# A change to a kernel

A Trainium2 kernel in Tile for eight cores. Each change is traced through the code before it is run; then its result is given, and at the end why.

## The inputs

From the reference program:

~~~python
D_MODEL = 1024
BATCH = 1
SEQ = 512
DEPTH = 1
CHUNK = 64
MEM_LEN = 256
HEAD_DIM = 64
SB_HEADS = 8
SB_WIDTH = SB_HEADS * HEAD_DIM
POOL_WINDOWS = (2, 4, 8, 16)
POOL_GROUPS = 4
POOL_GROUP_DIM = 64
POOL_WIDTH = POOL_GROUPS * POOL_GROUP_DIM
X_HEADS = 4
X_WIDTH = X_HEADS * HEAD_DIM
N_BRANCH = 3
IN_COLS = 3 * SB_WIDTH + POOL_WIDTH + X_WIDTH + N_BRANCH * D_MODEL
Q_BLOCK = 128
N_GROUPS = 4
EXPERTS_PER_GROUP = 4
N_EXPERTS = N_GROUPS * EXPERTS_PER_GROUP
TOP_K = 2
EXPERT_FF = 512
EPS = 1e-6
kernel_name = "stickbreak_pool_memxattn_hiermoe_trunk"
_drawn_inputs = setup_float32
def setup_float32(seed: int = 0) -> dict:
    key = jax.random.key(0)
    ks = jax.random.split(key, 24)
    f = jnp.float32
    L, D = DEPTH, D_MODEL
    def nrm(k, shape, fan_in):
        return jax.random.normal(k, shape, f) * (fan_in ** -0.5)
    def gain(k, shape):
        return 1.0 + 0.02 * jax.random.normal(k, shape, f)
    return {
        "x": jax.random.normal(ks[0], (BATCH, SEQ, D), f),
        "mem": jax.random.normal(ks[1], (BATCH, MEM_LEN, D), f),
        "norm_mix": gain(ks[2], (L, D)),
        "norm_mem": gain(ks[3], (L, D)),
        "w_in": nrm(ks[4], (L, D, IN_COLS), D),
        "w_pool": nrm(ks[5], (L, POOL_GROUPS, POOL_GROUP_DIM, POOL_GROUP_DIM), POOL_GROUP_DIM),
        "pool_scale": gain(ks[6], (L, POOL_WIDTH)),
        "w_kv_mem": nrm(ks[7], (L, D, 2 * X_WIDTH), D),
        "w_up_sb": nrm(ks[8], (L, SB_WIDTH, D), SB_WIDTH),
        "w_up_pool": nrm(ks[9], (L, POOL_WIDTH, D), POOL_WIDTH),
        "w_up_x": nrm(ks[10], (L, X_WIDTH, D), X_WIDTH),
        "w_out": nrm(ks[11], (L, D, D), D),
        "norm_ffn": gain(ks[12], (L, D)),
        "w_group": nrm(ks[13], (L, D, N_GROUPS), D),
        "b_group": 0.01 * jax.random.normal(ks[14], (L, N_GROUPS), f),
        "w_router": nrm(ks[15], (L, D, N_EXPERTS), D),
        "b_router": 0.01 * jax.random.normal(ks[16], (L, N_EXPERTS), f),
        "w_gate": nrm(ks[17], (L, N_EXPERTS, D, EXPERT_FF), D),
        "w_up": nrm(ks[18], (L, N_EXPERTS, D, EXPERT_FF), D),
        "w_down": nrm(ks[19], (L, N_EXPERTS, EXPERT_FF, D), EXPERT_FF),
        "norm_final": gain(ks[20], (D,)),
    }
def setup_float32(seed=0):
    import zlib
    import numpy as np
    out = dict(_drawn_inputs(seed))
    spreads = {}
    factors = {'norm_mix': 2.848,
     'norm_mem': 8.0,
     'pool_scale': 11.289,
     'b_group': 35.248,
     'b_router': 52.688,
     'norm_final': 8.689,
     'norm_ffn': 8.0}
    for name, (base, spread) in spreads.items():
        noise = np.random.default_rng([zlib.crc32(name.encode()), seed]).standard_normal(out[name].shape)
        drawn = base * np.exp(spread * noise) if base else spread * noise
        out[name] = __import__('jax').numpy.asarray(drawn.astype(out[name].dtype))
    for name, factor in factors.items():
        out[name] = (out[name] * factor).astype(out[name].dtype)
    return out
def setup_inputs():
    return {k: jnp.asarray(v).astype(jnp.bfloat16) for k, v in setup_float32(0).items()}
~~~

## The kernel

This version passes the check below. Parts that the changes do not touch are left out, as marked.

~~~python
import numpy as np
import ml_dtypes
import concourse.bass as bass
from concourse import mybir
from concourse.libnrt import PhysicalAddress, get_dma_mask_from_physical, logical_to_physical_core_id
F16 = mybir.dt.float16
BF = mybir.dt.bfloat16
F32 = mybir.dt.float32
AF = mybir.ActivationFunctionType
OP = mybir.AluOpType
AX = mybir.AxisListType
ET = mybir.EngineType
EPS = 1e-6
D = 1024
CAP = 128
def input_shard_spec():
    e = (None, ("core_a", "core_b", "hbm"), None, None)
    return {"w_gate": e, "w_up": e, "w_down": e}
def _consts(nc):
    i = np.arange(128)
    eye = np.eye(128, dtype=np.float32)
    tri = (i[:, None] >= i[None, :]).astype(np.float32)
    strict = (i[:, None] < i[None, :]).astype(np.float32)
    j = i % 64
    before = ((i[:, None] < j[None, :]) & (i[:, None] < 64)).astype(np.float32)
    iota1 = np.broadcast_to(i[None, :] + 1, (128, 128)).astype(np.float32)
    halves = (j[:, None] == j[None, :]).astype(np.float32)
    cbf = np.concatenate([eye, before, np.ones((128, 128)), iota1], 1).astype(ml_dtypes.bfloat16)
    c16 = np.concatenate([-tri, -np.ones((128, 128)), strict, eye, (strict - 1) * 60000], 1).astype(np.float16)
    c32 = np.concatenate([eye, halves], 1).astype(np.float32)
    band = np.zeros((8, 128, 304), np.float16)
    t, q = np.arange(128)[:, None], np.arange(144)[None, :]
    for c in range(8):
        w = 2 << (c // 2)
        inside = (q - t >= 0) & (q - t < w)
        own = (q == t).astype(np.float64)
        band[c, :, :144] = inside / w - own
        first = inside / np.minimum(q + 1.0, w) - own
        hi = first.astype(np.float16)
        band[c, :, 144:288] = hi
        band[c, :, 288:304] = (first - hi.astype(np.float64))[:, :16]
    return (nc.inline_tensor(cbf, "c_bf"), nc.inline_tensor(c16, "c_16"),
            nc.inline_tensor(c32, "c_32"), nc.inline_tensor(band, "c_band"))
def peer(arm, src, dst):
    a, b = (logical_to_physical_core_id(arm.logical - arm.logical % 8 + r, arm.node_id_4) for r in (src, dst))
    to = PhysicalAddress.from_phys(b, node_id=arm.node_id_4)
    return to, get_dma_mask_from_physical(a, b)
def kernel(tc, ins, outs):
    nc = tc.nc
    x, mem, out = ins["x"][0], ins["mem"][0], outs[0][0]
    w_in = ins["w_in"][0]
    pe, act, dve, pool, sp = nc.tensor, nc.scalar, nc.vector, nc.gpsimd, nc.sync
    d_bf, d_16, d_32, d_band = _consts(nc)
    with tc.sbuf_pool(name="sb", bufs=1) as sb, tc.sbuf_pool(name="wk", bufs=3) as wk, \
            tc.psum_pool(name="ps", bufs=8) as pp:
        def T(shape, dt, name, **kw):
            return sb.tile(shape, dt, name=name, **kw)
        def W(shape, dt, name, **kw):
            return wk.tile(shape, dt, name=name, tag=kw.pop("tag", name), **kw)
        def P(name, shape=(128, 512), dt=F32):
            return pp.tile(list(shape), dt, name=name, tag="bank")
        LNEXP = "natural_log_exp_and_others"
        act.preload_act_table_set(LNEXP)
        kp = "(k p) c -> p k c"
        pid = sp.partition_id()
# ... lines 66 to 75 left out
        act.dma_start(out=c16[:], in_=d_16[:, :])
        ident, before, onesb, iota1 = (cbf[:, k * 128:(k + 1) * 128] for k in range(4))
        ntri, nones, strict, ident16, negm = (c16[:, k * 128:(k + 1) * 128] for k in range(5))
        identf, halves = c32[:, 0:128], c32[:, 128:256]
        wqk = T([128, 8, 2, 64], BF, "wqk")
        wvu = T([128, 8, 96], BF, "wvu")
        wqx = T([128, 8, 64], BF, "wqx")
        wg = T([128, 8, 384], BF, "wg")
        for s in range(2):
            sp.dma_start(out=wqk[:, :, s, :], in_=w_in[:, bass.ds(pid * 64 + s * 512, 64)].rearrange(kp, p=128))
        sp.dma_start(out=wvu[:, :, 0:64], in_=w_in[:, bass.ds(pid * 64 + 1024, 64)].rearrange(kp, p=128))
        sp.dma_start(out=wvu[:, :, 64:96], in_=w_in[:, bass.ds(pid * 32 + 1536, 32)].rearrange(kp, p=128))
# ... lines 88 to 105 left out
        sp.dma_start(out=wpool[:], in_=ins["w_pool"][0].rearrange("g (s p) o -> p (g s) o", p=32))
        wsb = T([128, 4, D], BF, "wsb")
        wxm = T([128, 2, D], BF, "wxm")
        w_sb = ins["w_up_sb"][0].rearrange(kp, p=128)
        sp.dma_start(out=wsb[:, 0:2, :], in_=w_sb[:, 0:2, :])
        sp.dma_start(out=rows[32:40, :], in_=ins["norm_ffn"][0].rearrange("(k p) -> k p", p=128))
        sp.dma_start(out=wsb[:, 2:4, :], in_=w_sb[:, 2:4, :])
        sp.dma_start(out=rows[40:42, :], in_=ins["pool_scale"][0].rearrange("(k p) -> k p", p=128))
        sp.dma_start(out=wxm[:], in_=ins["w_up_x"][0].rearrange(kp, p=128))
        wo = T([128, 8, D], BF, "wo")
        wo_v = ins["w_out"][0].rearrange(kp, p=128)
        xres = T([128, 512], BF, "xres")
# ... lines 118 to 122 left out
        eu = T([128, 2, 8, 512], BF, "eu")
        ed = T([128, 2, 4, D], BF, "ed")
        def half_row(tile, src, h):
            return tile[64 * h:64 * h + 64, :], src[512 * h:512 * h + 512].partition_broadcast(64)
        small = [(c32[:], d_32[:, :]), (cbf[:, 128:512], d_bf[:, 128:512])]
        small += [(xres[64 * h:64 * h + 64, :], x[bass.ds(pid * 64, 64), 512 * h:512 * h + 512]) for h in range(2)]
# ... lines 129 to 132 left out
        for n in range(4):
            sp.dma_start(out=wo[:, 2 * n:2 * n + 2, :], in_=wo_v[:, 2 * n:2 * n + 2, :])
            sp.dma_start(out=small[2 * n][0], in_=small[2 * n][1])
            sp.dma_start(out=small[2 * n + 1][0], in_=small[2 * n + 1][1])
        for o, i in small[8:10]:
            sp.dma_start(out=o, in_=i)
        def load_up(e, t, w, after=None):
            for s in range(2):
                ks = slice(4 * s, 4 * s + 4)
                held(sp.dma_start(out=t[:, e, ks], in_=ins[w][0, e].rearrange(kp, p=128)[:, ks]), after)
        def load_down(e, after=None):
            for s in range(2):
                ks = slice(2 * s, 2 * s + 2)
                held(sp.dma_start(out=ed[:, e, ks], in_=ins["w_down"][0, e].rearrange(kp, p=128)[:, ks]), after)
        def held(dma, after):
            if after is not None:
                tc.add_manual_dep(dma.ins, after.ins.name,
                                  mybir.DependencyInfo(mybir.DependencyClass.Sync, mybir.DependencyReason.DATA),
                                  reason="leave the DMA rings to the exchange")
        load_up(0, eg, "w_gate")
        epsc = T([128, 1], F32, "epsc")
# ... lines 154 to 159 left out
        dve.memset(onesf[:], 1.0)
        def warm(n, m=128):
            wp = P("wp", (128, 512))
            for _ in range(n):
                pe.matmul(wp[0:m, :], lhsT=zz[:, 0:m], rhs=zz[:], start=True, stop=True)
        gc = T([128, 32], F32, "gc")
        gcq = T([128, 8, 2], F32, "gcq")
        def column_gains(row, n, lo):
            gps = P("gps", (128, 32), BF)
            pe.transpose(gps[:, 0:n], rows[row:row + n, :], ident[row:row + n, row:row + n])
            dve.tensor_copy(gc[:, lo:lo + n], gps[:, 0:n])
        def gains(lo, sh):
            return gc[:, lo:lo + 8].unsqueeze(2).to_broadcast([128, 8, sh])
        d_all = T([32, 8, 2, 64], F16, "d_all")
        o_sb = T([128, 8, 64], F16, "o_sb")
        o_xa = T([128, 8, 64], F16, "o_xa")
        g_all = T([128, 8, 3, 64], F32, "g_all")
        h_all = T([128, 8, 512], BF, "h_all")
        q_all = T([128, 8, 2], F32, "q_all")
        r_all = [T([128, 8, n], BF, f"r_all{u}") for u, n in enumerate((256, 128, 128))]
        f_all = h_all
        shared = [d_all, o_sb, o_xa, g_all, h_all, q_all] + r_all
        with tc.collective(replica_groups=[list(range(8))], shared_outs=[s[:] for s in shared], sems=13) as cc, \
                tc.manual_schedule(engines={ET.PE, ET.Activation, ET.DVE, ET.Pool, ET.SP}):
            sems = list(cc.sems)
            def exchange(dst, src, acquire, n=1, **kw):
                s = sems.pop(0)
                inc = 0
                if n == 1:
                    dst, src = [dst], [src]
                for a, b in zip(dst, src):
                    inc += cc.remote_dma_broadcast_einops(a, b, remote_sem=s, **kw)
                cc.wait_inc(s, inc, acquire=[acquire])
            class Norm:
                def __init__(self, tiles, nm):
                    n = len(tiles)
                    self.tiles, self.n, self.nm = tiles, n, nm
                    self.T = T([128, 8, n * 128], BF, f"T_{nm}")
                    self.ssq = T([128, n], F32, f"ssq_{nm}")
                    self.rst = T([128, n], F32, f"rst_{nm}")
                    self.rr = T([128, n * 128], F32, f"rr_{nm}")
                def transpose(self, t):
                    tp = P("tp", (128, 8, 128), BF)
                    for k in range(8):
                        pe.transpose(tp[:, k, :], self.tiles[t][:, k * 128:(k + 1) * 128], ident)
                    dve.tensor_copy(self.T[:, :, t * 128:(t + 1) * 128], tp[:])
                def square(self, t):
                    junk = W([128, D], BF, "junk", tag="f")
                    act.activation(junk[:], self.tiles[t][:], AF.Square, accum_out=self.ssq[:, t:t + 1])
                def rstd(self):
                    act.activation(self.rst[:], self.ssq[:], AF.Ln, scale=1.0 / D, bias=epsc[:])
                    act.activation(self.rst[:], self.rst[:], AF.Exp, scale=-0.5)
                def spread(self):
                    n = self.n
                    rp = P(f"rp_{self.nm}", (128, n * 128))
                    dg = W([128, n, 128], F32, "dg", tag="f")
                    dve.tensor_tensor(dg[:], ident.unsqueeze(1).to_broadcast([128, n, 128]),
                                      self.rst[:].unsqueeze(2).to_broadcast([128, n, 128]), OP.mult)
                    pe.matmul(rp[:], lhsT=onesf[:], rhs=dg[:].rearrange("p n c -> p (n c)"), start=True, stop=True)
                    self.rp = rp
            X, M = Norm(xs, "x"), Norm(ms, "m")
# ... lines 221 to 241 left out
            pool.tensor_tensor(wvu16[:, :, 96:128], wu32[:], wvu16[:, :, 64:96], OP.subtract)
            def split(w, g, nm):
                w32 = T([128, 8, 64], F32, "w32" + nm, tag="x1" if g else "pT")
                w2 = T([128, 8, 128], F16, nm)
                pool.tensor_tensor(w32[:], w[:], gains(g, 64), OP.mult)
                pool.tensor_copy(w2[:, :, 0:64], w32[:])
                pool.tensor_tensor(w2[:, :, 64:128], w32[:], w2[:, :, 0:64], OP.subtract)
                return w2
# ... lines 250 to 262 left out
            vup = P("vup", (128, 4, 128))
            def project_vu(ts):
                for t in ts:
                    for k in range(8):
                        pe.matmul(vup[:, t, :], lhsT=xT[:, k, t * 128:(t + 1) * 128], rhs=wvu16[:, k, :],
                                  start=(k == 0), stop=(k == 7))
# ... lines 269 to 290 left out
            wg16 = T([128, 8, 384], F16, "wg16")
            def scale_gates(ks):
                for k in ks:
                    dve.tensor_scalar(wg16[:, k, :], wg[:, k, :], gc[:, k:k + 1], None, OP.mult)
            def gate_logits(s):
                gp = P("gp")
                for k in range(8):
                    pe.matmul(gp[:], lhsT=wg16[:, k, 128 * s:128 * s + 128], rhs=xT[:, k, :], start=(k == 0), stop=(k == 7))
                return gp
            def gate_scale(s, gp):
                dve.tensor_tensor(gt[:, s].rearrange("p s t -> p (s t)"), gp[:], rr[:], OP.mult)
            def gate_tanh(s):
                gs_ = gt[:, s].rearrange("p s t -> p (s t)")
                act.activation(gs_, gs_, AF.Tanh, scale=0.5)
# ... lines 305 to 347 left out
            dve.tensor_tensor(kn[:], kxp[:], rrm[:], OP.mult)
            act.copy(kx1[0:64, :], kn[0:64, :])
            act.copy(kx1[64:128, :], kn[0:64, :])
            dve.tensor_tensor(qn[:], qxp[:], rr[:], OP.mult)
            act.copy(qx1[:], qn[:])
            pool.tensor_copy(kx2[0:64, :], kx1[0:64, :])
            pool.tensor_copy(qx2[64:128, :], qx1[0:64, :])
            dve.tensor_tensor(kt[64:128, :], kn[0:64, :], kx1[0:64, :], OP.subtract)
            dve.tensor_tensor(kx2[64:128, :], kt[64:128, :], kn[64:128, :], OP.add)
            dve.tensor_tensor(v16[:], vup[:, :, 0:64], rstb, OP.mult)
            dve.tensor_tensor(un[:], vup[:, :, 64:128], rstb, OP.mult)
            dve.tensor_tensor(vx[:], vxp[:], rstm[:].unsqueeze(2).to_broadcast([128, 2, 32]), OP.mult)
            dve.tensor_tensor(qx2[0:64, :], qn[0:64, :], qx1[0:64, :], OP.subtract)
            pool.tensor_tensor(u32[:], un[:, :, 0:32], un[:, :, 32:64], OP.add)
            pool.tensor_copy(uh[:], u32[:])
            pool.tensor_tensor(ul[:], u32[:], uh[:], OP.subtract)
            for jb in range(4):
                n = 512 - 128 * jb
                cp = zps[jb]
                pe.matmul(cp[:, :128], lhsT=ident16, rhs=negm, start=False, stop=False, skip_group_check=True)
                pe.matmul(cp[:, :n], lhsT=ntri, rhs=sps[jb][:], start=False, stop=(jb == 3), skip_group_check=True)
                for kb in range(jb + 1, 4):
                    pe.matmul(cp[:, (kb - jb) * 128:n], lhsT=nones, rhs=sps[kb][:], start=False, stop=(kb == 3),
                              skip_group_check=True)
                a = T([128, n], F16, f"a{jb}")
                act.activation(a[:], cp[:, :n], AF.Exp)
                aa.append(a)
            gate_scale(0, gp0)
            nmx = T([128, 4], F32, "nmx")
            sme = T([128, 4], F32, "sme")
            scp, p16s = [], []
            for t2 in range(2):
                sp_ = P("scp", (128, 2, 256))
                for u in range(2):
                    sl = slice((2 * t2 + u) * 128, (2 * t2 + u + 1) * 128)
                    pe.matmul(sp_[:, u, :], lhsT=qx1[:, sl], rhs=kx1[:], start=True, stop=False)
                    pe.matmul(sp_[:, u, :], lhsT=qx2[:, sl], rhs=kx2[:], start=False, stop=True)
                n2 = nmx[:, 2 * t2:2 * t2 + 2]
                dve.tensor_reduce(n2, sp_[:], AX.X, OP.max, negate=True)
                dve.tensor_scalar(n2, n2, 0.125, None, OP.mult)
                scp.append(sp_)
            avp = P("avp")
            for jb in range(4):
                pe.matmul(avp[0:64, jb * 128:], lhsT=v16[:, jb, :], rhs=aa[jb][:], start=(jb == 0), stop=(jb == 3))
            act.copy(osb[:], avp[0:64, :].rearrange("p (s t) -> p s t", t=64))
            exchange(o_sb[0:64], osb[:], o_sb[0:64], rearrange="R p S t -> S p R t")
            for t in range(4):
                p32 = W([128, 256], F32, "p32", tag="p32", bufs=2)
                p16 = W([128, 256], F16, "p16", bufs=4)
                act.activation(p32[:], scp[t // 2][:, t % 2, :], AF.Exp, scale=0.125, bias=nmx[:, t:t + 1], accum_out=sme[:, t:t + 1])
                dve.reciprocal(sme[:, t:t + 1], sme[:, t:t + 1])
                dve.tensor_scalar(p16[:], p32[:], sme[:, t:t + 1], None, OP.mult)
                p16s.append(p16)
            gate_tanh(0)
            gp1 = gate_logits(1)
            dp = P("dp")
            first = True
            for src in (uh, ul):
                for t in range(4):
                    n = min(144, 512 - 128 * t)
                    b = band[:, 144:144 + n] if t == 0 else band[:, 0:n]
                    pe.matmul(dp[0:32, t * 128:t * 128 + n], lhsT=src[:, t, :], rhs=b, start=first, stop=False,
                              skip_group_check=True)
                    first = False
            pe.matmul(dp[0:32, 0:16], lhsT=uh[:, 0, :], rhs=band[:, 288:304], start=False, stop=True, skip_group_check=True)
            d2 = T([32, 8, 2, 64], F16, "d2")
            dpv = dp[0:32, :].rearrange("p (s t) -> p s t", t=64)
            act.copy(d2[:, :, 0, :], dpv)
            dve.tensor_tensor(d2[:, :, 1, :], dpv, d2[:, :, 0, :], OP.subtract)
            exchange(d_all[:], d2[:], d_all[:], rearrange="R p S l t -> S p R l t")
            gate_scale(1, gp1)
            gate_tanh(1)
            exchange(g_all[:, :, 0:2], gt[:, 0:2], g_all[:, :, 0:2], rearrange="R p b S t -> S p R b t")
            ptp = [P("ptp", (128, 512), F16) for _ in range(2)]
            for t in range(4):
                for m in range(2):
                    pe.transpose(ptp[m][:, t * 128:(t + 1) * 128], p16s[t][:, m * 128:(m + 1) * 128], ident16)
            pT = T([128, 2, 512], F16, "pT")
            act.copy(pT[:, 0, :], ptp[0][:])
            dve.tensor_copy(pT[:, 1, :], ptp[1][:])
            gp2 = gate_logits(2)
# ... lines 429 to 433 left out
            dve.tensor_copy(oxa[:], xap[0:32, :].rearrange("p (s t) -> p s t", t=64))
            exchange(g_all[:, :, 2], gt[:, 2], g_all[:, :, 2], rearrange="R p S t -> S p R t")
            exchange(o_xa[0:32], oxa[:], o_xa[0:32], rearrange="R p S t -> S p R t")
            act.preload_act_table_set(LNEXP)
            column_gains(32, 10, 16)
            gwr = T([128, 8, 20], F32, "gwr")
# ... lines 440 to 451 left out
            for k in range(2):
                dve.tensor_scalar(pl32[:, k, :], plp[:, k, :], gc[:, 24 + k:25 + k], None, OP.mult)
            dve.tensor_copy(plh[:], pl32[:])
            dve.tensor_tensor(pll[:], pl32[:], plh[:], OP.subtract)
            upl = P("upl", (128, 8, 64))
            for m in range(8):
# ... lines 458 to 462 left out
            x1p = P("x1p")
            pe.matmul(x1p[:], lhsT=ident, rhs=xres[:], start=True, stop=False, skip_group_check=True)
            usb = P("usb", (128, 8, 64))
            ux = P("ux", (128, 8, 64))
# ... lines 467 to 471 left out
            dve.tensor_copy(o_sb[64:128, 0:8:2, :], o_sb[0:64, 1:8:2, :])
            act.copy(o_xa[32:64, 0:8:4, :], o_xa[0:32, 1:8:4, :])
            pool.tensor_copy(o_xa[64:96, 0:8:4, :], o_xa[0:32, 2:8:4, :])
            dve.tensor_copy(o_xa[96:128, 0:8:4, :], o_xa[0:32, 3:8:4, :])
            dve.scalar_tensor_tensor(t1[:], gv[:, 8:16], 1.0, upl[:], OP.add, OP.mult)
            for mm in range(2):
                msl = slice(4 * mm, 4 * mm + 4)
                for w, n, o, src in ((wsb, 4, usb, o_sb), (wxm, 2, ux, o_xa)):
                    for m in range(4 * mm, 4 * mm + 4):
                        for r in range(n):
                            pe.matmul(o[:, m, :], lhsT=w[:, r, m * 128:(m + 1) * 128], rhs=src[:, r * (8 // n), :],
                                      start=(r == 0), stop=(r == n - 1))
                dve.scalar_tensor_tensor(t0[:, msl], gv[:, 4 * mm:4 * mm + 4], 1.0, usb[:, msl], OP.add, OP.mult)
                dve.tensor_tensor(t0[:, msl], t0[:, msl], t1[:, msl], OP.add)
                last_gate = dve.scalar_tensor_tensor(t2_[:, msl], gv[:, 16 + 4 * mm:20 + 4 * mm], 1.0, ux[:, msl], OP.add, OP.mult)
                dve.tensor_tensor(t0[:, msl], t0[:, msl], t2_[:, msl], OP.add)
                act.activation(mh[:, msl], t0[:, msl], AF.Copy, scale=0.5)
                if mm == 0:
                    load_up(0, eu, "w_up", last_gate)
                    load_up(1, eg, "w_gate", last_gate)
            for k in range(8):
                for h in range(2):
                    pe.matmul(x1p[64 * h:64 * h + 64, :], lhsT=mh[:, k, :], rhs=wo[:, k, 512 * h:512 * h + 512],
                              start=False, stop=(k == 7), skip_group_check=True)
            x1 = T([128, 512], F32, "x1")
            def row_rstd(src, nm):
                junk = W([128, 512], F32, "junkf", tag="f")
                sq = T([128, 1], F32, f"sq_{nm}")
                act.activation(junk[:], src, AF.Square, accum_out=sq[:])
                return sq
            def rstd_of(sq, nm):
                sqp = P(f"sqp_{nm}", (128, 1))
                pe.matmul(sqp[:], lhsT=halves, rhs=sq[:], start=True, stop=True)
                r = T([128, 1], F32, f"r_{nm}")
                act.activation(r[:], sqp[:], AF.Ln, scale=1.0 / D, bias=epsc[:])
                act.activation(r[:], r[:], AF.Exp, scale=-0.5)
                return r
            sq1 = row_rstd(x1p[:], "1")
            dve.tensor_copy(x1[:], x1p[:])
            xtp = P("xtp")
            for j in range(4):
                pe.transpose(xtp[:, j * 128:(j + 1) * 128], x1[:, j * 128:(j + 1) * 128], identf)
            x1T = T([128, 4, 2, 64], F32, "x1T", tag="xs3")
            r1 = rstd_of(sq1, "1")
            dve.tensor_copy(x1T[:].rearrange("p j h t -> p (j h t)"), xtp[:])
            h2 = T([128, 512], BF, "h2", tag="qx1")
            dve.scalar_tensor_tensor(h2[:], x1[:], r1[:], g2b[:], OP.mult, OP.mult)
            exchange(h_all[:], h2[:], h_all[:], repeat="R p f -> S p R f")
            lgp = P("lgp", (64, 20))
            for j in range(4):
                for h in range(2):
                    pe.matmul(lgp[:], lhsT=x1T[:, j, h, :], rhs=gwr[:, 4 * h + j, :], start=(j + h == 0), stop=(j + h == 4))
            lg = T([64, 20], F32, "lg")
            dve.scalar_tensor_tensor(lg[:], lgp[:], r1[0:64, :], brow[:], OP.mult, OP.add)
            gmx = T([64, 1], F32, "gmx")
            ngm = T([64, 1], F32, "ngm")
            dve.tensor_reduce(gmx[:], lg[:, 0:4], AX.X, OP.max)
            ng = T([64, 4], F32, "ng")
            dve.tensor_scalar(ng[:], lg[:, 0:4], gmx[:], -1e30, OP.is_lt, OP.mult)
            elm = T([64, 4, 4], F32, "elm")
            dve.tensor_tensor(elm[:], lg[:, 4:20].rearrange("p (g e) -> p g e", g=4), ng[:].unsqueeze(2).to_broadcast([64, 4, 4]), OP.add)
            elf = elm[:].rearrange("p g e -> p (g e)")
            dve.tensor_scalar(ngm[:], gmx[:], -1.0, None, OP.mult)
            gex = T([64, 4], F32, "gex")
            gsm = T([64, 1], F32, "gsm")
            act.activation(gex[:], lg[:, 0:4], AF.Exp, bias=ngm[:], accum_out=gsm[:])
            top = T([64, 8], F32, "top")
            dve.max(top[:], elf)
            nv1 = T([64, 1], F32, "nv1")
            dve.tensor_scalar(nv1[:], top[:, 0:1], -1.0, None, OP.mult)
            dve.reciprocal(gsm[:], gsm[:])
            pr = T([64, 16], F32, "pr")
            act.activation(pr[:], elf, AF.Exp, bias=nv1[:])
            pm = T([64, 16], F32, "pm")
            psm = T([64, 1], F32, "psm")
            dve.scalar_tensor_tensor(pm[:], elf, top[:, 1:2], pr[:], OP.is_ge, OP.mult, accum_out=psm[:])
            gate = T([64, 8, 2], F32, "gate")
            dve.reciprocal(psm[:], psm[:])
            dve.tensor_scalar(gate[:].rearrange("p s e -> p (s e)"), pm[:], psm[:], gsm[:], OP.mult, OP.mult)
            mp = P("mp")
            pe.matmul(mp[:], lhsT=identf, rhs=x1[:], start=True, stop=False, skip_group_check=True)
            warm(3)
            exchange([q_all[0:64], q_all[64:128]], [gate[:], gate[:]], q_all[:], n=2, rearrange="R p S e -> S p R e")
            mb = T([128, 8, 2], BF, "mb")
            slots = dve.tensor_scalar(mb[:], q_all[:], 0.0, None, OP.is_gt)
            load_up(1, eu, "w_up", slots)
            load_down(0)
            load_down(1)
            for o, i in small[10:]:
                sp.dma_start(out=o, in_=i)
            rkp = P("rkp", (128, 8, 2))
            pe.matmul(rkp[:].rearrange("p r e -> p (r e)"), lhsT=before[0:64, :], rhs=mb[0:64].rearrange("p r e -> p (r e)"),
                      start=True, stop=False, skip_group_check=True)
            for r in range(7):
                pe.matmul(rkp[:, r + 1:8, :], lhsT=onesb[0:64, :], rhs=mb[0:64, r:r + 1, :].to_broadcast([64, 7 - r, 2]),
                          start=False, stop=(r == 6), skip_group_check=True)
            rk = T([128, 8, 2], BF, "rk")
            dve.scalar_tensor_tensor(rk[:], rkp[:], 1.0, mb[:], OP.add, OP.mult)
            S = T([128, 8, 2, CAP], BF, "S", tag="wg16")
            for r in range(0, 8, 2):
                dve.tensor_tensor(S[:, r:r + 2], rk[:, r:r + 2].unsqueeze(3).to_broadcast([128, 2, 2, CAP]),
                                  iota1.unsqueeze(1).unsqueeze(1).to_broadcast([128, 2, 2, CAP]), OP.is_equal)
            q16 = T([64, 8, 2], F16, "q16")
            dve.tensor_copy(q16[:], q_all[0:64])
            xt = T([128, 8, 2 * CAP], BF, "xt", tag="T_m")
            xp = [[P(f"xp{jp}{h}", (128, 2, 256)) for h in range(2)] for jp in range(2)]
            for r in range(8):
                for j in range(4):
                    for h in range(2):
                        sl = slice(64 * h, 64 * h + 64)
                        gather = pe.matmul(xp[j // 2][h][:, j % 2, :], lhsT=h_all[sl, r, j * 128:(j + 1) * 128],
                                  rhs=S[sl, r].rearrange("p e c -> p (e c)"), start=(r == 0 and j % 2 == 0), stop=(r == 7),
                                  skip_group_check=True)
            for jp in range(2):
                act.copy(xt[:, 2 * jp:2 * jp + 2, :], xp[jp][0][:])
                dve.tensor_copy(xt[:, 4 + 2 * jp:6 + 2 * jp, :], xp[jp][1][:])
            act.preload_act_table_set("silu_and_others")
            stp = P("stp", (128, 2, 8, 64), BF)
            gsp = P("gsp", (128, 2))
            for e in range(2):
                for r in range(8):
                    pe.transpose(stp[:, e, r, :], S[0:64, r, e, :], ident[0:64, 0:64])
                    pe.matmul(gsp[:, e:e + 1], lhsT=S[0:64, r, e, :], rhs=q16[:, r, e:e + 1], start=(r == 0), stop=(r == 7))
            gs = T([128, 2], F32, "gs")
            dve.tensor_copy(gs[:], gsp[:])
            ST = T([128, 2, 8, 64], BF, "ST", tag="wqk")
            stcopy = lambda: act.copy(ST[:, 0], stp[:, 0])
            stcopy1 = lambda: dve.tensor_copy(ST[:, 1], stp[:, 1])
            ats = []
            for e in range(2):
                ap_, up_ = P("ap_", (128, 4, CAP)), P("up_", (128, 4, CAP))
                for w, o in ((eg, ap_), (eu, up_)):
                    for f in range(4):
                        for k in (0, 1, 4, 5, 2, 3, 6, 7):
                            pe.matmul(o[:, f, :], lhsT=w[:, e, k, f * 128:(f + 1) * 128], rhs=xt[:, k, e * CAP:(e + 1) * CAP],
                                      start=(k == 0), stop=(k == 7))
                sg = W([128, 4, CAP], F32, "sg", tag="f")
                aT = T([128, 4, CAP], BF, f"aT{e}", tag=("kn", "kt")[e])
                act.activation(sg[:], ap_[:], AF.Silu)
                dve.tensor_tensor(aT[:], sg[:], up_[:], OP.mult)
                ats.append(aT)
                (stcopy1 if e else stcopy)()
            act.preload_act_table_set(LNEXP)
            ys = []
            for e in range(2):
                y = T([128, D], BF, f"y{e}", tag=f"m{e}")
                for h in range(2):
                    yep = P("yep")
                    for f in range(4):
                        pe.matmul(yep[:], lhsT=ats[e][:, f, :], rhs=ed[:, e, f, 512 * h:512 * h + 512], start=(f == 0), stop=(f == 3))
                    if h:
                        act.activation(y[:, 512 * h:512 * h + 512], yep[:], AF.Copy, scale=gs[:, e:e + 1])
                    else:
                        dve.tensor_scalar(y[:, 512 * h:512 * h + 512], yep[:], gs[:, e:e + 1], None, OP.mult)
                ys.append(y)
            pieces = ((0, 256), (256, 128), (384, 128))
            for u, (c0, n) in enumerate(pieces):
                per = 512 // n
                snd = T([128, 8, n], BF, f"snd{u}", tag=("T_x", "wo", "wsb")[u])
                for g in range(8 // per):
                    op_ = P("op_", (128, per, n))
                    for q in range(per):
                        r = per * g + q
                        for e in range(2):
                            for h in range(2):
                                pe.matmul(op_[64 * h:64 * h + 64, q, :], lhsT=ST[:, e, r, :],
                                          rhs=ys[e][:, 512 * h + c0:512 * h + c0 + n],
                                          start=(e == 0), stop=(e == 1))
                    if g % 2:
                        act.copy(snd[:, per * g:per * g + per, :], op_[:])
                    else:
                        dve.tensor_copy(snd[:, per * g:per * g + per, :], op_[:])
                exchange(r_all[u][:], snd[:], r_all[u][:], rearrange="R p S f -> S p R f")
            for u, (c0, n) in enumerate(pieces):
                for r in range(8):
                    pe.matmul(mp[:, c0:c0 + n], lhsT=ident, rhs=r_all[u][:, r, :], start=False, stop=(r == 7),
                              skip_group_check=True)
            r2_ = rstd_of(row_rstd(mp[:], "2"), "2")
            fo = T([128, 512], BF, "fo", tag="qx2")
            dve.scalar_tensor_tensor(fo[:], mp[:], r2_[:], g3b[:], OP.mult, OP.mult)
            near, far0, far1 = sems.pop(0), sems.pop(0), sems.pop(0)
            lower, upper = slice(0, 64), slice(64, 128)
            for arm in tc.SwitchCoreId([ET.Pool], n=128):
                rank = arm.logical % 8
                if rank:
                    to, mask = peer(arm, rank, 0)
                    for sem, rows_ in ([(near, slice(0, 128))] if rank < 4 else [(far0, lower), (far1, upper)]):
                        cc.remote_dma(f_all[rows_, rank, :], fo[rows_, :], remote_sem=sem, pid=to.pnc, routing_id=to.rid,
                                      dma_engine_mask=mask)
                else:
                    for sem, rows_, ranks in ((near, slice(0, 128), (1, 2, 3)), (far0, lower, (4, 5, 6, 7)),
                                              (far1, upper, (4, 5, 6, 7))):
                        inc = sum(peer(arm, r, 0)[1].bit_count() for r in ranks)
                        cc.wait_inc(sem, inc, acquire=[f_all[rows_, ranks[0]:ranks[-1] + 1, :]])
            out_v = out.rearrange("(r t) f -> t r f", t=64)
            halves_ = ((lower, slice(0, 512)), (upper, slice(512, 1024)))
            for rows_, cs in halves_:
                sp.dma_start(out=out[0:64, cs], in_=fo[rows_, :])
            for r0, r1 in ((1, 4), (4, 8)):
                for rows_, cs in halves_:
                    sp.dma_start(out=out_v[:, r0:r1, cs], in_=f_all[rows_, r0:r1, :])
~~~

## The check

Each version is built for the chip and then run in the instruction-level simulator with its race detector on. The run must end, and the outputs must be finite and agree with the reference within bounds. A version can fail by a data race, a semaphore race, a deadlock, NaN or inf, wrong values, a read of memory that it has not written, or a refusal by the build. The simulator fills memory that was never written with NaN and refuses most reads of bytes that still belong to an earlier tile. Tile gives a tile its slot at its first write; tiles of one tag take their slots in the order in which the code first writes them, while other ready work may be reordered; a deadlock over slots is found when the kernel is built.

## Change 1, to the kernel above

~~~diff
--- before.py
+++ after.py
@@ -6,6 +6,7 @@
 F16 = mybir.dt.float16
 BF = mybir.dt.bfloat16
 F32 = mybir.dt.float32
+I32 = mybir.dt.int32
 AF = mybir.ActivationFunctionType
 OP = mybir.AluOpType
 AX = mybir.AxisListType
@@ -548,9 +549,7 @@
             gate = T([64, 8, 2], F32, "gate")
             dve.reciprocal(psm[:], psm[:])
             dve.tensor_scalar(gate[:].rearrange("p s e -> p (s e)"), pm[:], psm[:], gsm[:], OP.mult, OP.mult)
-            mp = P("mp")
-            pe.matmul(mp[:], lhsT=identf, rhs=x1[:], start=True, stop=False, skip_group_check=True)
-            warm(3)
+            warm(10)
             exchange([q_all[0:64], q_all[64:128]], [gate[:], gate[:]], q_all[:], n=2, rearrange="R p S e -> S p R e")
             mb = T([128, 8, 2], BF, "mb")
             slots = dve.tensor_scalar(mb[:], q_all[:], 0.0, None, OP.is_gt)
@@ -565,40 +564,47 @@
             for r in range(7):
                 pe.matmul(rkp[:, r + 1:8, :], lhsT=onesb[0:64, :], rhs=mb[0:64, r:r + 1, :].to_broadcast([64, 7 - r, 2]),
                           start=False, stop=(r == 6), skip_group_check=True)
-            rk = T([128, 8, 2], BF, "rk")
+            cntp = P("cntp", (128, 2))
+            for r in range(8):
+                pe.matmul(cntp[:], lhsT=onesb[0:64, :], rhs=mb[0:64, r, :], start=(r == 0), stop=(r == 7))
+            rk = T([128, 8, 2], F16, "rk")
             dve.scalar_tensor_tensor(rk[:], rkp[:], 1.0, mb[:], OP.add, OP.mult)
+            def one_hot(S, rk):
+                for r in range(0, 8, 2):
+                    dve.tensor_tensor(S[:, r:r + 2], rk[:, r:r + 2].unsqueeze(3).to_broadcast([128, 2, 2, CAP]),
+                                      iota1.unsqueeze(1).unsqueeze(1).to_broadcast([128, 2, 2, CAP]), OP.is_equal)
             S = T([128, 8, 2, CAP], BF, "S", tag="wg16")
-            for r in range(0, 8, 2):
-                dve.tensor_tensor(S[:, r:r + 2], rk[:, r:r + 2].unsqueeze(3).to_broadcast([128, 2, 2, CAP]),
-                                  iota1.unsqueeze(1).unsqueeze(1).to_broadcast([128, 2, 2, CAP]), OP.is_equal)
+            one_hot(S, rk)
             q16 = T([64, 8, 2], F16, "q16")
             dve.tensor_copy(q16[:], q_all[0:64])
-            xt = T([128, 8, 2 * CAP], BF, "xt", tag="T_m")
-            xp = [[P(f"xp{jp}{h}", (128, 2, 256)) for h in range(2)] for jp in range(2)]
-            for r in range(8):
-                for j in range(4):
-                    for h in range(2):
-                        sl = slice(64 * h, 64 * h + 64)
-                        gather = pe.matmul(xp[j // 2][h][:, j % 2, :], lhsT=h_all[sl, r, j * 128:(j + 1) * 128],
-                                  rhs=S[sl, r].rearrange("p e c -> p (e c)"), start=(r == 0 and j % 2 == 0), stop=(r == 7),
-                                  skip_group_check=True)
-            for jp in range(2):
-                act.copy(xt[:, 2 * jp:2 * jp + 2, :], xp[jp][0][:])
-                dve.tensor_copy(xt[:, 4 + 2 * jp:6 + 2 * jp, :], xp[jp][1][:])
-            act.preload_act_table_set("silu_and_others")
-            stp = P("stp", (128, 2, 8, 64), BF)
-            gsp = P("gsp", (128, 2))
-            for e in range(2):
+            most = T([128, 1], I32, "most")
+            dve.tensor_reduce(most[:], cntp[:], AX.X, OP.max)
+            def gather(S):
+                xt = T([128, 8, 2 * CAP], BF, "xt", tag="T_m")
+                xp = [[P(f"xp{jp}{h}", (128, 2, 256)) for h in range(2)] for jp in range(2)]
                 for r in range(8):
-                    pe.transpose(stp[:, e, r, :], S[0:64, r, e, :], ident[0:64, 0:64])
-                    pe.matmul(gsp[:, e:e + 1], lhsT=S[0:64, r, e, :], rhs=q16[:, r, e:e + 1], start=(r == 0), stop=(r == 7))
-            gs = T([128, 2], F32, "gs")
-            dve.tensor_copy(gs[:], gsp[:])
-            ST = T([128, 2, 8, 64], BF, "ST", tag="wqk")
-            stcopy = lambda: act.copy(ST[:, 0], stp[:, 0])
-            stcopy1 = lambda: dve.tensor_copy(ST[:, 1], stp[:, 1])
-            ats = []
-            for e in range(2):
+                    for j in range(4):
+                        for h in range(2):
+                            sl = slice(64 * h, 64 * h + 64)
+                            pe.matmul(xp[j // 2][h][:, j % 2, :], lhsT=h_all[sl, r, j * 128:(j + 1) * 128],
+                                      rhs=S[sl, r].rearrange("p e c -> p (e c)"), start=(r == 0 and j % 2 == 0), stop=(r == 7),
+                                      skip_group_check=True)
+                for jp in range(2):
+                    act.copy(xt[:, 2 * jp:2 * jp + 2, :], xp[jp][0][:])
+                    dve.tensor_copy(xt[:, 4 + 2 * jp:6 + 2 * jp, :], xp[jp][1][:])
+                return xt
+            def slot_gates(S, tag):
+                stp = P("stp", (128, 2, 8, 64), BF)
+                gsp = P("gsp", (128, 2))
+                for e in range(2):
+                    for r in range(8):
+                        pe.transpose(stp[:, e, r, :], S[0:64, r, e, :], ident[0:64, 0:64])
+                        pe.matmul(gsp[:, e:e + 1], lhsT=S[0:64, r, e, :], rhs=q16[:, r, e:e + 1], start=(r == 0), stop=(r == 7))
+                gs = T([128, 2], F32, "gs" + tag)
+                dve.tensor_copy(gs[:], gsp[:])
+                ST = T([128, 2, 8, 64], BF, "ST" + tag, tag=tag)
+                return stp, gs, ST
+            def expert_up(e, xt):
                 ap_, up_ = P("ap_", (128, 4, CAP)), P("up_", (128, 4, CAP))
                 for w, o in ((eg, ap_), (eu, up_)):
                     for f in range(4):
@@ -609,39 +615,77 @@
                 aT = T([128, 4, CAP], BF, f"aT{e}", tag=("kn", "kt")[e])
                 act.activation(sg[:], ap_[:], AF.Silu)
                 dve.tensor_tensor(aT[:], sg[:], up_[:], OP.mult)
-                ats.append(aT)
-                (stcopy1 if e else stcopy)()
-            act.preload_act_table_set(LNEXP)
-            ys = []
-            for e in range(2):
-                y = T([128, D], BF, f"y{e}", tag=f"m{e}")
+                return aT
+            def expert_down(e, aT, gs, tag):
+                y = T([128, D], BF, f"y{tag}", tag=tag)
                 for h in range(2):
                     yep = P("yep")
                     for f in range(4):
-                        pe.matmul(yep[:], lhsT=ats[e][:, f, :], rhs=ed[:, e, f, 512 * h:512 * h + 512], start=(f == 0), stop=(f == 3))
+                        pe.matmul(yep[:], lhsT=aT[:, f, :], rhs=ed[:, e, f, 512 * h:512 * h + 512], start=(f == 0), stop=(f == 3))
                     if h:
                         act.activation(y[:, 512 * h:512 * h + 512], yep[:], AF.Copy, scale=gs[:, e:e + 1])
                     else:
                         dve.tensor_scalar(y[:, 512 * h:512 * h + 512], yep[:], gs[:, e:e + 1], None, OP.mult)
-                ys.append(y)
+                return y
+            xt = gather(S)
+            act.preload_act_table_set("silu_and_others")
+            stp, gs, ST = slot_gates(S, "wqk")
+            ats = [expert_up(0, xt)]
+            act.copy(ST[:, 0], stp[:, 0])
+            ats.append(expert_up(1, xt))
+            dve.tensor_copy(ST[:, 1], stp[:, 1])
+            act.preload_act_table_set(LNEXP)
+            ys = [expert_down(e, ats[e], gs, f"m{e}") for e in range(2)]
+            def scatter(op_, ST, ys, q, r, c0, n):
+                for e in range(2):
+                    for h in range(2):
+                        pe.matmul(op_[64 * h:64 * h + 64, q, :], lhsT=ST[:, e, r, :],
+                                  rhs=ys[e][:, 512 * h + c0:512 * h + c0 + n], start=(e == 0), stop=(e == 1))
+            extra = T([128, 8, 512], F32, "extra", tag="wo")
+            def overflow(p):
+                rk2 = T([128, 8, 2], F16, "rk2")
+                dve.tensor_scalar(rk2[:], rk[:], float(CAP * p), None, OP.subtract)
+                S2 = T([128, 8, 2, CAP], BF, "S2", tag="wg16")
+                one_hot(S2, rk2)
+                xt2 = gather(S2)
+                stp2, gs2, ST2 = slot_gates(S2, "wqx2")
+                act.copy(ST2[:, 0], stp2[:, 0])
+                dve.tensor_copy(ST2[:, 1], stp2[:, 1])
+                at2 = [expert_up(e, xt2) for e in range(2)]
+                ys2 = [expert_down(e, at2[e], gs2, ("wkx2", "wqk16")[e]) for e in range(2)]
+                for r in range(8):
+                    op_ = P("op_", (128, 1, 512))
+                    scatter(op_, ST2, ys2, 0, r, 0, 512)
+                    if p == 1:
+                        dve.tensor_copy(extra[:, r, :], op_[:, 0, :])
+                    else:
+                        dve.tensor_tensor(extra[:, r, :], extra[:, r, :], op_[:, 0, :], OP.add)
+            many = nc.values_load(most[0:1, 0:1], engines=[ET.PE, ET.Activation, ET.DVE], min_val=0, max_val=512)
+            with tc.If(many > CAP, preferred_fallthrough_block=False):
+                overflow(1)
+                for p in range(2, 512 // CAP):
+                    with tc.If(many > CAP * p, preferred_fallthrough_block=False):
+                        overflow(p)
+                act.preload_act_table_set(LNEXP)
+            snd_all = T([128, 8, 512], BF, "snd", tag="T_x")
             pieces = ((0, 256), (256, 128), (384, 128))
+            many_v = nc.values_load(most[0:1, 0:1], engines=[ET.DVE], min_val=0, max_val=512)
             for u, (c0, n) in enumerate(pieces):
                 per = 512 // n
-                snd = T([128, 8, n], BF, f"snd{u}", tag=("T_x", "wo", "wsb")[u])
+                snd = snd_all[:].rearrange("p r f -> p (r f)")[:, 8 * c0:8 * (c0 + n)].rearrange("p (r f) -> p r f", f=n)
                 for g in range(8 // per):
                     op_ = P("op_", (128, per, n))
                     for q in range(per):
-                        r = per * g + q
-                        for e in range(2):
-                            for h in range(2):
-                                pe.matmul(op_[64 * h:64 * h + 64, q, :], lhsT=ST[:, e, r, :],
-                                          rhs=ys[e][:, 512 * h + c0:512 * h + c0 + n],
-                                          start=(e == 0), stop=(e == 1))
+                        scatter(op_, ST, ys, q, per * g + q, c0, n)
                     if g % 2:
                         act.copy(snd[:, per * g:per * g + per, :], op_[:])
                     else:
                         dve.tensor_copy(snd[:, per * g:per * g + per, :], op_[:])
-                exchange(r_all[u][:], snd[:], r_all[u][:], rearrange="R p S f -> S p R f")
+                with tc.If(many_v > CAP, preferred_fallthrough_block=False):
+                    dve.tensor_tensor(snd, snd, extra[:, :, c0:c0 + n], OP.add)
+                exchange(r_all[u][:], snd, r_all[u][:], rearrange="R p S f -> S p R f")
+            mp = P("mp")
+            pe.matmul(mp[:], lhsT=identf, rhs=x1[:], start=True, stop=False, skip_group_check=True)
             for u, (c0, n) in enumerate(pieces):
                 for r in range(8):
                     pe.matmul(mp[:, c0:c0 + n], lhsT=ident, rhs=r_all[u][:, r, :], start=False, stop=(r == 7),
~~~

### Trace

**Step 1. The hunks in order.**
- Header: adds `I32`.
- Gate tail: the `mp` bank and its fp32 matmul leave; `warm(3)` becomes `warm(10)`.
- Ranks: new bank `cntp` (128,2); `rk` goes BF to F16; `one_hot` wraps the same loop; new `most` [128,1] int32.
- `gather`, `slot_gates`, `expert_up`, `expert_down` become functions, with tags `T_m`, `wqk`, `kn`/`kt`, `m0`/`m1` in the first pass.
- New `scatter`, `extra` (tag `wo`) and `overflow(p)` with S2 (`wg16`), xt2 (`T_m`), ST2 (`wqx2`), y2 (`wkx2`, `wqk16`).
- Two `values_load`, nested `tc.If`, one `tc.If` per piece.
- `snd` becomes three views of `snd_all` (tag `T_x`); `mp` comes back after the pieces.

**Step 2. `mp` moved.** Is x1 still there? `mp` reads `x1` and `identf` after the last piece. Every tile the printed code makes after `x1` carries another tag; tag `"x1"` itself was used by `split`'s `w32`, earlier. A tile is released only after all its accessors, so the later read extends the life. In PSUM, the matmul with `start=True` covers all 512 columns of the bank and 128 partitions, setting every bit. The next writes to the bank are the `r_all` matmuls with `start=False`: they add. Values are as before.

**Step 3. Banks.** Eight slots, one tag. After `warm`, `wp` has no reader and is released after its matmuls. `rkp` and `cntp` are each freed by a DVE read. `gather` holds 4 banks (2x256x4 = 2 KiB each), `slot_gates` adds `stp` (2x8x64x2 = 2 KiB) and `gsp`: 6. The xp copies are issued before those, so at `expert_up(0)` two more banks fit at once, and at `expert_up(1)` the xp banks have been copied by work that waits on nothing later. `stp` stays until its DVE copy after `expert_up(1)`; live then: `stp`, perhaps `gsp`, four up banks. `mp` comes after the pieces with one bank and no longer occupies a slot through the expert phase. No cycle of slots arises.

**Step 4. Counts.** `cntp` sums over r = 0..7, `lhsT=onesb[0:64, :]` (K = 64, M = 128), `rhs=mb[0:64, r, :]` (64x2). First trip clears, trip 4 adds, trip 7 ends. Every partition gets the number of tokens per local expert, at most 8x64 = 512, exact in fp32. `tensor_reduce(most, cntp, X, max)` has one PSUM input, an SBUF int32 output; the Vector engine computes in fp32 and integers below 2^24 are exact, by the Trainium skill's Vector page. A max adds nothing, so there is no rounding accumulation. A reduce over the free axis is legal there.

**Step 5. F16 ranks.** `rk = (rkp + 1) * mb` lies in 0..512; F16 holds integers to 2048 exactly. The comparison against `iota1` (BF, 1..128) is done in fp32. Rank 1 hits slot 0, rank 128 slot 127, rank 129 none. `rk2 = rk - 128p` maps 129 to 1; an unassigned token gives -128p, which matches none. Each token lands in exactly one pass.

**Step 6. First pass order.** `stcopy` was called after `expert_up(0)`'s multiply and `stcopy1` after `expert_up(1)`'s; the new lines put `act.copy(ST[:, 0], ...)` and `dve.tensor_copy(ST[:, 1], ...)` at the same places. ACT and DVE read one `stp` bank; Tile serialises same-bank accesses of two engines. `expert_down` and `scatter` keep flags and indices.

**Step 7. Who writes the condition?** `values_load(most[0:1, 0:1], engines=[PE, Activation, DVE])` reads bytes written by the DVE reduce, under that name, well before; Tile tracks the tile access. The body of `overflow` uses only `pe`, `act`, `dve`, which are exactly the engines loaded. No DMA, Pool or SP instruction is inside. `many_v` is DVE only, and its body is one `dve.tensor_tensor`. Both loads see the same untouched word, so both conditions agree.

**Step 8. Is the branch taken with these inputs?** The earlier version dropped any token of rank above 128 and agrees with the reference, which suggests counts at most 128, though it does not prove it. Both outcomes are followed.

**Step 9. Branch taken.** p = 1: S2 takes `wg16` after S's last reader (`slot_gates`); xt2 takes `T_m` after `expert_up(1)`; at2 take `kn`/`kt` after `expert_down`; ST2 and y2 use tags other than `wqk`, `m0`, `m1`, so ST and ys survive for the pieces. `wqx2`, `wkx2` and `wqk16` come from left-out lines; each new tile is 2 KiB, and a `split` result [128,8,128] F16 is also 2 KiB. `h_all`, `eg`, `eu`, `ed`, `q16`, `rk` are still whole. r = 0..7: `op_` is (128,1,512), one bank; two column halves on separate quadrants, e = 0 starts, e = 1 adds. p = 1 copies into all of `extra`, p = 2, 3 add, and those run only inside the p = 1 branch. Silu runs with LNEXP preloaded; the ScalarE page says a load is put before every activation needing one.

**Step 10. Branch not taken.** `extra` is never written; its only readers stand under `many_v > CAP`, also not taken. No stale read. `extra` is 8x512x4 = 16 KiB, `wo` 8x1024x2 = 16 KiB.

**Step 11. `snd_all` views.** Flat 4096 columns: u = 0 takes 0..2047 as (8,256), u = 1 2048..3071 as (8,128), u = 2 3072..4095. Disjoint, complete, 8 KiB equal to `T_x` (8x512x2). u = 0: per = 2, g = 0..3, DVE on even, ACT on odd; u = 1: per = 4, g = 0, 1. Could piece 1's write hit piece 0's outgoing DMA? Disjoint bytes. The conditional add reads what ACT and DVE wrote and precedes the `exchange`, both through tracked tile accesses; its in-place operands coincide element for element.

**Step 12. Peers and semaphores.** 13 sems: seven exchanges up to `q_all`, three pieces, then `near`, `far0`, `far1`. Unchanged. `f_all` is `h_all`, now read later by `overflow`. A peer writes rank 0's `f_all` only after its own `fo`, which needs rank 0's three pieces; piece 0's matmuls follow the branch's gathers on PE, where matmuls complete in program order. Ordered.

**Step 13. Control flow in the manual schedule.** `tc.If` is a tracing construct whose waits Tile generates; `tc.SwitchCoreId` already branches in the same region. How the builder carries slot releases out of a nested `tc.If` is not something the Trainium skill says; nothing printed shows a fault there.

**Step 14. Weighing.** No certain fault was met. The riskiest new access is `extra[:, :, c0:c0 + n]`, written in one branch and read in another; `with tc.If(many_v > CAP, ...)` on the same unmodified `most` closes it. Residual doubt lies in the build: allocation inside conditionals and the int32 reduce. The forecast is a pass.

Verdict before the run: it passes the check (chance of passing: 70 in 100).

### Result

The version passed the check.

## Why change 1 passed

A near version deadlocked:

~~~text
concourse.bass_interp.DeadlockException: Deadlock detected!
Tile xp00_1194 (needed by I-1185, BassTileConditionalBlock from kernel.py::666) is waiting for a slot of tag 'bank' of pool 'ps' (bufs=8); only 1 of that tag's slots is held (by mp_844), but this control-flow block can't start until as many are free as its body uses.
If the tiles on a line above must be live at the same time, raise bufs= for their tag or give some of them another tag.
Core 0, ins I-2190, InstTensorLoad from kernel.py::674 deadlocked waiting for instruction I-1185, BassTileConditionalBlock from kernel.py::666 to start in instruction I-2190
[cut]
~~~

From that version to this one:

~~~diff
--- before.py
+++ after.py
@@ -550,7 +550,5 @@
             dve.reciprocal(psm[:], psm[:])
             dve.tensor_scalar(gate[:].rearrange("p s e -> p (s e)"), pm[:], psm[:], gsm[:], OP.mult, OP.mult)
-            mp = P("mp")
-            pe.matmul(mp[:], lhsT=identf, rhs=x1[:], start=True, stop=False, skip_group_check=True)
-            warm(3)
+            warm(10)
             exchange([q_all[0:64], q_all[64:128]], [gate[:], gate[:]], q_all[:], n=2, rearrange="R p S e -> S p R e")
             mb = T([128, 8, 2], BF, "mb")
@@ -687,4 +685,6 @@
                     dve.tensor_tensor(snd, snd, extra[:, :, c0:c0 + n], OP.add)
                 exchange(r_all[u][:], snd, r_all[u][:], rearrange="R p S f -> S p R f")
+            mp = P("mp")
+            pe.matmul(mp[:], lhsT=identf, rhs=x1[:], start=True, stop=False, skip_group_check=True)
             for u, (c0, n) in enumerate(pieces):
                 for r in range(8):
~~~

The place most likely to break was PSUM slots around `with tc.If(many > CAP, ...)`. The deciding rule comes from the message: a conditional block "can't start until as many are free as its body uses". Tag `bank` has `bufs=8`.

`overflow` asks for four `xp` banks, then `stp2` and `gsp2`, then `ap_` and `up_` for each expert, then `yep` and `op_`. The message shows that 7 free banks were not enough, so the body uses 8.

In the near version `mp` was written before the branch, and its last accesses, the adds of the `r_all` matmuls and the reads of the final norm, come after it. `mp_844` was therefore held over the whole block and could not be released first. The block I-1185 waited for a bank that only later work could free, and I-2190, likely the `many_v` load, waited behind it.

In this version `mp = P("mp")` and its `start=True` matmul stand after the pieces loop, so `mp` has no slot yet when the block starts. Every bank of the first pass (`xp`, `stp`, `gsp`, `ap_`, `up_`, `yep`) has its last reader before the `If`, so all 8 can become free. Moving `mp` does not change its sum, since `x1` and `identf` are still intact. Whether these inputs take the branch is not shown.

On a chip. No chip run of this version is shown, and a pass in the simulator leaves that open.

The trace in hindsight. Step 3 decided it: `mp` "no longer occupies a slot through the expert phase". It counted banks only for the first pass, though, and never asked what the conditional block needs at its start. Step 13 left slots in a nested `tc.If` open as unknown; the message supplies the rule for when such a block may start, and the pass settles that this version builds, the int32 reduce included.

Step 10 is false: "its only readers stand under `many_v > CAP`". `overflow(p)` for p = 2 and 3 also reads `extra`, in `dve.tensor_tensor(extra[:, r, :], extra[:, r, :], ...)`. Those reads are nested in the `many > CAP` block after the p = 1 copy, so no stale read follows.

Step 9 leaned on left-out lines for tags `wqx2`, `wkx2`, `wqk16`.

To carry over. When a change adds a `tc.If` whose body uses all slots of a PSUM tag, check that no tile of that tag is first written before the block and last used after it.
